# A change to a kernel

A Trainium2 kernel in raw Bass. Each change is traced through the code before it is run; then its result is given, and at the end why.

## The inputs

From the reference program:

~~~python
D_MODEL = 1024
BATCH = 1
SEQ = 256
DEPTH = 2
CHUNK = 64
RMS_EPS = 1e-6
CONV_WIDTH = D_MODEL // 2
SHORT_CONV_K = 3
SB_HEADS = 8
SB_HEAD_DIM = 64
SB_WIDTH = SB_HEADS * SB_HEAD_DIM
Q_BLOCK = 128
EVEN_PROJ = 3 * CONV_WIDTH + 3 * SB_WIDTH
EVEN_MIX = CONV_WIDTH + SB_WIDTH
D_INNER = 2 * D_MODEL
SSM_HEAD_DIM = 64
SSM_HEADS = D_INNER // SSM_HEAD_DIM
SSM_GROUPS = 8
SSM_HPG = SSM_HEADS // SSM_GROUPS
SSM_STATE = 128
SSM_CONV_K = 4
SSM_CONV_DIM = D_INNER + 2 * SSM_GROUPS * SSM_STATE
ODD_PROJ = D_INNER + SSM_CONV_DIM + SSM_HEADS
N_EXPERT_GROUPS = 4
EXPERTS_PER_GROUP = 8
N_EXPERTS = N_EXPERT_GROUPS * EXPERTS_PER_GROUP
TOP_K_EXPERT = 2
EXPERT_FF = 512
MOE_BLOCK = 256
kernel_name = 'hybrid_conv_stickbreak_ssd_hmoe'
~~~

The reference program's inputs, by name, type and shape:

~~~text
x: float32 [1, 256, 1024]
even_w_in: float32 [1, 1024, 3072]
even_conv_w: float32 [1, 3, 512]
even_w_out: float32 [1, 1024, 1024]
odd_in_proj: float32 [1, 1024, 6176]
odd_conv_w: float32 [1, 4, 4096]
odd_conv_b: float32 [1, 4096]
odd_dt_bias: float32 [1, 32]
odd_a_log: float32 [1, 32]
odd_d_skip: float32 [1, 32]
odd_norm_w: float32 [1, 2048]
odd_out_proj: float32 [1, 2048, 1024]
norm_mix: float32 [2, 1024]
norm_ffn: float32 [2, 1024]
router_g_w: float32 [2, 1024, 4]
router_g_b: float32 [2, 4]
router_e_w: float32 [2, 4, 1024, 8]
router_e_b: float32 [2, 4, 8]
expert_w_gate: float32 [2, 32, 1024, 512]
expert_w_up: float32 [2, 32, 1024, 512]
expert_w_down: float32 [2, 32, 512, 1024]
final_norm: float32 [1024]
~~~

## The kernel

This version passes the check below. Parts that the changes do not touch are left out, as marked.

~~~python
from contextlib import ExitStack
import concourse.bass as bass
from concourse import mybir
F32 = mybir.dt.float32
BF16 = mybir.dt.bfloat16
I32 = mybir.dt.int32
ALU = mybir.AluOpType
ACT = mybir.ActivationFunctionType
AX = mybir.AxisListType.X
P = 128
D = 1024
KC = D // P
TT = 2
SEQ = TT * P
# ... lines 15 to 18 left out
HEADS = 32
XB0, BB0, CB0 = 2048, 4096, 5120
DT0 = 6144
NE = 32
NG = 4
EPG = 8
FF = 512
QUAD = 4
CAP = 32
LOOP = range(2, 7)
SLOT = [0, 1, 2, 0, 1, 2, 0, 1] + [2, 0, 1, 0] * len(LOOP) + [1, 2, 0, 1]
DSLOT = [0, 1, 2, 3, 4, 0, 1, 2] + [4, 0, 1, 2] * len(LOOP) + [4, 0, 1, 3]
# ... lines 31 to 35 left out
LISTED = 8
FAR = 1000
OV_AT = 27
# ... lines 39 to 44 stand in the diff
EPS = 1e-6
BIG = 1.0e30
STEEP = 2.0 ** 80
APART = 2.0 ** 120
ds = bass.ds
PARAMS = (("conv", P), ("vec", 60), ("dskip", HEADS // 2), ("nffn", 2 * KC), ("rbias", 2 * (NG + NE)),
          ("wr", 2 * KC * (NG + NE + 1)), ("dtb", HEADS), ("alog", HEADS), ("wdt", KC * HEADS))
def uses(slots, s, n):
    return slots[:n].count(s)
def gu_loads(l, e):
    s = SLOT[e]
    n = uses(SLOT, s, e + 1)
    pieces = ((5, 3) if n == 1 else (6, 5))[s] if s < 2 else (3, 1)[l]
    earlier = uses(SLOT, s, NE) + (6, 5, 3)[s] if l else 0
# ... lines 59 to 69 left out
x_in0 x_in1 x_in2 x_in3 x_tok0 x_tok1 par_in fnorm_in out_stored
consts_pool
c0_in c1_in c2_in wo_in
gu_in0 gu_in1 gu_in2 dn_in0 dn_in1 dn_in2 dn_in3 dn_in3b dn_in4
dve_chain act_chain pool_chain ovf_chain
z_abs x_sq x_row x_hnt wr_done
sq_part ssq  tok_t hs_done res_in gu_res cnt_done ss_done ss_copied ss_t row_done row_copied hn_in raw_in bc0_norm
wv_in0 wv_in0b wv_in0c wv_in0d wv_in1 wqk_in0 wqk_in0b wqk_in1 wcg_in wout_in
v_done v_copied qk_done qk_copied gch_done hid_copied ch_done conv_done gb_done gb_used eo
sum_sq mean_sq rstd h_part y_ready
z_done z_copied z_log att_in att_exp att_t att_copied av_done av_copied oproj
dt_pre dt_ln dt_a cum_done cum_used alog_exp
z1_done z1_exp z1_silu x1_done x1_tap x1_conv x1_exp x1_silu bc_done bc_tap bc_conv bc_exp bc_silu
# ... lines 83 to 88 stand in the diff
def trunk_program(nc, x, x_cols, e_v, e_qk, e_ch, e_gb, e_out, o_z, o_x, o_bc, o_out, params_in,
                  expert_w_in, expert_w_down, final_norm, out):
    with ExitStack() as ctx:
# ... lines 92 to 95 left out
        S = {n: ctx.enter_context(nc.semaphore(n)) for n in SEMS}
# ... lines 97 to 100 left out
        def chunks(first, n):
            return front[:, NORM + CHUNK * first:NORM + CHUNK * (first + n)]
# ... lines 103 to 106 left out
        hsq = hs[:, :, :, :].rearrange("p t k m -> p (t k m)").rearrange("p (k s) -> p k s", k=KC)
        hnT = sb("hnT", [P, KC, SEQ])
        w_gu = [chunks(1, 4), chunks(5, 4)]
        w_dn = [sb(f"w_dn{s}", [P, FF // P, D]) for s in range(2)]
        w_dn4 = sb("w_dn4", [P, FF // P, D])
        w_x = sb("w_x", [P, 4, 2 * D])
# ... lines 113 to 130 left out
        esum = sb("esum", [P, NG + NE + 1])
# ... lines 132 to 141 left out
        def param(name):
            first = sum(n for _, n in PARAMS[:[a for a, _ in PARAMS].index(name)])
# ... lines 144 to 148 left out
        wdt = param("wdt").rearrange("p (k n) -> p k n", k=KC)
# ... lines 150 to 156 left out
        XDN = ARENA - FF // P * D
# ... lines 158 to 160 left out
        dn_rows = [[w_dn[i][:, j, :] for j in range(FF // P)] for i in range(3)]
        dn_rows.append([hn_flat[:, 0:D], hn_flat[:, D:], arena[:, DN3:DN3 + D], arena[:, DN3 + D:XDN]])
        dn_rows.append([w_dn4[:, j, :] for j in range(FF // P)])
        dn3_parts = [a.rearrange("p (j n) -> p j n", n=D) for a in (hn_flat, arena[:, DN3:XDN])]
# ... lines 165 to 200 left out
        raw = arena[:, 0:KC * SEQ].rearrange("p (k s) -> p k s", k=KC)
        dsR = sq[0:HEADS + 1, 0, :]
        ms, rg, rt = take(SEQ), take(SEQ), take(SEQ)
        csT = rt[0:HEADS, :]
        dtv, dta, csn = (take(TT, HEADS) for _ in range(3))
        w0 = take(HEADS)
# ... lines 207 to 210 left out
        PG = take(2 * SEQ, rows=NE)
        quad_slots = take(TT, QUAD * CAP)
        xs = take(KC, QUAD * CAP)
        o_iota = take(NE)
        yq = take(QUAD, 256)
# ... lines 216 to 221 stand in the diff
        o_slot = take(1)
        ov_first = take(OV_LIST)
        ov_cum, ov_ids, ov_base = take(NE), take(OV_LIST), take(OV_LIST)
        o_eg, o_hT = o_prod[:, 0, :], o_prod[:, 1, :]
# ... lines 226 to 231 left out
        def take_route(*shape, rows=P):
# ... lines 233 to 235 left out
            v = arena[0:rows, first_used[0]:first_used[0] + n]
# ... lines 237 to 240 left out
        lg = lower[:, 0:TT * (NG + NE)].rearrange("p (t e) -> p t e", t=TT)
# ... lines 242 to 249 left out
        def norm_parts():
            return [(t, i) for t in range(TT) for i in range(2)]
        sums = st[:, 0:4, :].rearrange("p a t -> p (a t)").rearrange("p (t a) -> p t a", t=TT)
        fnorm = w_x[:, 1, 0:D]
        y_out = w_c[0][:, :, :, :].rearrange("p k a b -> p (k a b)").rearrange("p (t d) -> p t d", t=TT)
        acc = ps("acc", [P, 4, 512])
        pa, pb, wa, wb = (ps(n, [P, 512]) for n in ("pa", "pb", "wa", "wb"))
        BANKS = [pa, pb, wa, wb]
        TOK = [pa, pb, wa, pa]
        pa2, pb2 = (b[:, :].rearrange("p (a b) -> p a b", a=2) for b in (pa, pb))
        def sums_of(t, i):
            return acc[:, 2 * i:2 * i + 2, SEQ * t:SEQ * t + SEQ]
        xz = [(pb, pa)[g % 2] for g in range(ODD_UNITS)]
        bcs = [pb if g and g % 2 == 0 else pa for g in range(ODD_UNITS)]
        xz2, bcs2 = ([b[:, :].rearrange("p (a b) -> p a b", a=2) for b in banks] for banks in (xz, bcs))
        B_ps = pb
        o_B = pa
        XG = pb[:, :].rearrange("p (k s) -> p k s", k=KC // 2)
# ... lines 268 to 274 stand in the diff
        cs_d = nc.dram_tensor("cs_rows", (HEADS, SEQ), F32, kind="Internal").ap()
        block = ctx.enter_context(nc.Block())
        @block.sync
        def _(sp_):
# ... lines 279 to 294 left out
            def expert_part(l, e, part, after=None, which=None, half=None):
                if after is not None:
                    sp_.wait_ge(S["dn_done" if part == 2 else "gu_done"], after + 1)
# ... lines 298 to 301 left out
                w = (expert_w_in, None, expert_w_down)[part][l, ds(e if which is None else which, 1), :, :]
# ... lines 303 to 307 left out
                s, rows = DSLOT[e], w.rearrange("a (p j) n -> p (a j) n", p=P)
                if s == 4:
                    sp_.dma_start(w_dn4[:, :, :], rows).then_inc(S["dn_in4"], 16)
# ... lines 311 to 319 stand in the diff
                                      ).then_inc((S["dn_in3"], S["dn_in3b"])[i], 16)
            def rows_in(l, e, dst, k0, k1, sem):
                sp_.dma_start(dst, expert_w_in[l, e][:, 2 * FF * k0:2 * FF * k1]).then_inc(S[sem], 16)
            def late_rows(l, e, k0, k1, sem):
                rows_in(l, e, (late3, late4)[e - 3][:, 2 * FF * k0:2 * FF * k1], k0, k1, sem)
            def half_page(l, e, half):
                k0, k1 = KC // 2 * half, KC // 2 * half + KC // 2
                s = SLOT[e]
                rows_in(l, e, w_gu[s][:, 2 * FF * k0:2 * FF * k1], k0, k1, ("gu_in0", "gu_in1", "gu_in2")[s])
            def overflow_weights(l):
# ... lines 330 to 332 left out
                with sp_.If(k0 < k1):
                    sp_.wait_ge(S["dn_done"], NE * l + OV_AT + 1)
# ... lines 335 to 347 left out
            def expert_stream(l):
# ... lines 349 to 352 left out
                for n, (e, k0, k1) in enumerate(((3, 4, 5), (3, 5, 6), (3, 6, 8), (4, 0, 1), (4, 2, 4), (4, 4, 6), (4, 6, 8))):
# ... lines 354 to 356 left out
                for e in range(PRE, NE - 2):
                    which = expert_at(l, e)
                    for part in (2, 0):
                        expert_part(l, e, part, NE * l + previous(DSLOT if part == 2 else SLOT, e), which)
# ... lines 361 to 368 left out
            def late_params():
                sp_.dma_start(params[:, :], params_in).then_inc(S["par_in"], 16)
            for n in range(KC // 2):
                c = slice(NORM + 2 * SEQ * n if n else 0, NORM + 2 * SEQ * (n + 1))
                sp_.dma_start(front[:, c], x_cols[:, c]).then_inc(S[("x_in0", "x_in1", "x_in2", "x_in3")[n]], 16)
                half, k = divmod(2 * n, KC // 2)
                sp_.dma_start(we_v[:, 0, 2 * n:2 * n + 2, :], e_v[0, half][:, k:k + 2, :]
                              ).then_inc(S[("wv_in0", "wv_in0b", "wv_in0c", "wv_in0d")[n]], 16)
# ... lines 377 to 380 left out
            for half in range(2):
                k = slice(KC // 2 * half, KC // 2 * half + KC // 2)
                sp_.dma_start(we_v[:, 1, k, :], e_v[1, half]).then_inc(S["wv_in1"], 16)
# ... lines 384 to 460 left out
            sp_.wait_ge(S["dn_in3b"], 2 * uses(DSLOT, 3, NE) * 16)
            sp_.dma_start(fnorm, final_norm.partition_broadcast(P)).then_inc(S["fnorm_in"], 16)
            for t, i, sem, n in ((0, 0, "sum_sq", 5), (0, 1, "y_ready", 3), (1, 0, "sum_sq", 6), (1, 1, "y_ready", 4)):
# ... lines 464 to 501 left out
        def _(act):
            chain = Chain(act, S["act_chain"])
            def af(*a, **k):
                return nc.scalar.activation(*a, **k)
# ... lines 506 to 511 left out
            def route_squares(l):
                for n, (k0, k1) in enumerate(PIECES):
                    act.wait_ge(S["h_part"], 9 * l + n + 1)
                    af(hsq[:, k0:k1, :], resT[:, k0:k1, :], ACT.Square).then_inc(S["sq_part"], 1)
# ... lines 516 to 519 left out
            def tokens(l):
# ... lines 521 to 523 left out
                if l:
                    for half in range(2):
                        act.wait_ge(S["tok_t"], 4 + 2 * half + 2)
# ... lines 527 to 548 left out
            def even_v(i, bank):
# ... lines 550 to 556 left out
                af(vA[:, :, 256 * i:256 * i + 256], bank, ACT.Copy).then_inc(S["v_copied"], 1)
            def even_qk(u, bank):
                act.wait_ge(S["qk_done"], u + 1)
                af(qS[u % 2], bank[:, 0, :], ACT.Copy, scale=HD ** -0.5)
                af(kS[u % 2], bank[:, 1, :], ACT.Copy).then_inc(S["qk_copied"], 1)
            def even_hid(u, bank):
# ... lines 563 to 565 left out
                af(hidS, bank[:, 1, :], ACT.Copy).then_inc(S["hid_copied"], 1)
# ... lines 567 to 582 left out
            def even_attention_out(u):
                act.wait_ge(S["av_done"], u + 1)
                af(mixA[:, EVEN_UNITS + u, :], acc[:, 2 + u % 2, 0:SEQ], ACT.Copy).then_inc(S["av_copied"], 1)
# ... lines 586 to 610 left out
            def outputs_of(l, e):
                q, j = divmod(e, QUAD)
                act.wait_ge(S["dn_done"], NE * l + e + 1)
                if j == 0:
                    act.wait_ge(S["comb_part"], q * 4 + (NE * l + 4))
                for c in range(4):
                    r = slice(32 * c, 32 * c + 32)
                    ins = af(yq[r, (c + j) % 4, :], Y_ps[r, :], ACT.Copy)
                ins.then_inc(S["y_copied"], 1)
            def overflow(k):
                act.wait_ge(S["ov_gu"], k + 1)
                af(o_eg, GU[0][:, 0, :], ACT.Exp, scale=-1.0).then_inc(S["ov_act"], 1)
                act.wait_ge(S["ov_dn"], k + 1)
                af(o_y, Y_ps, ACT.Copy).then_inc(S["ov_act"], 1)
            def output_alone(l, e):
# ... lines 626 to 632 stand in the diff
                act.wait_ge(S["route_d"], l + 1)
                af(ee[:, :, 0:5], dd[:, :, 0:5], ACT.Exp, scale=1.0 / STEEP).then_inc(S["route_e"], 1)
                for e in range(NE):
                    E = NE * l + e
                    if e == 1:
                        act.wait_ge(S["pos_t"], l + 1)
                        af(PG, pb[0:NE, :], ACT.Copy).then_inc(S["pg_done"], 1)
# ... lines 640 to 643 left out
                    if 0 < e <= ALONE:
                        outputs_of(l, e - 1)
                    if e == NE - 3:
                        output_alone(l, e - 1)
                        output_alone(l, e)
                    if e == NE - 1:
                        output_alone(l, e - 1)
# ... lines 651 to 653 left out
                    if e == WIDE + 1:
                        act.wait_ge(S["w_dn"], l + 1)
                        af(o_y, Y_ps, ACT.Copy).then_inc(S["w_act"], 1)
                    if e == OV_AT + 1:
                        act.wait_ge(S["table_done"], l + 1)
                        k0 = act.value_load(table[0:1, l:l + 1], min_val=0, max_val=OV_LIST)
                        k1 = act.value_load(table[0:1, l + 1:l + 2], min_val=0, max_val=OV_LIST)
# ... lines 661 to 667 stand in the diff
                return af(e, e, ACT.Exp, scale=-1.0)
            def odd_z(g):
                act.wait_ge(S["z1_done"], g + 1)
                chain.link(af(ez, xz2[g], ACT.Exp, scale=-1.0))
                sigmoid(ez).then_inc(S["z1_exp"], 1)
            def first_tap(src, tiles):
                for j, tile in enumerate(tiles):
# ... lines 675 to 697 left out
                act.wait_ge(S["seg_done"], g + 1)
                af(decay, decay, ACT.Exp).then_inc(S["decay_done"], 1)
            def odd_rstd(g):
# ... lines 701 to 709 stand in the diff
            act.wait_ge(S["ss_done"], 1)
            af(dsR, wb[0:HEADS + 1, 0:SEQ], ACT.Copy).then_inc(S["ss_copied"], 1)
            act.wait_ge(S["ss_t"], 1)
            row_rstd(token_rows(wa)[:, :, HEADS])
            act.wait_ge(S["par_in"], 16)
# ... lines 715 to 720 left out
            af(rg, wb[:, SEQ:], ACT.Copy).then_inc(S["row_copied"], 1)
            odd_bc_tap(0)
            act.wait_ge(S["cum_done"], 1)
            af(csT[:, :], wa[0:HEADS, 0:SEQ], ACT.Copy).then_inc(S["cs_copied"], 1)
# ... lines 725 to 730 left out
            for g in range(ODD_UNITS):
# ... lines 732 to 739 left out
                if more:
                    odd_bc(g + 1)
# ... lines 742 to 751 stand in the diff
                act.wait_ge(S["y_ready"], t + 1)
                act.wait_ge(S["rstd"], TT + NORMS - 1 + t)
                af(y_out[:, t, 0:512], y_out[:, t, 0:512], ACT.Copy, scale=st[:, 4, t:t + 1]).then_inc(S["sum_sq"], 1)
        @block.vector
        def _(dve):
# ... lines 757 to 765 left out
            def residual_mixer(l):
                def residual(n):
                    k0, k1 = PIECES[n]
                    dve.wait_ge(S["eo"], 5 * l + n + 1)
                    v.tensor_tensor(resT[:, k0:k1, :], resT[:, k0:k1, :],
                                    acc[:, :, :].rearrange("p b (k s) -> p (b k) s", k=2)[:, k0:k1, :], ALU.add
                                    ).then_inc(S["h_part"], 1)
                def add_squares(n, a, m):
                    dve.wait_ge(S["sq_part"], 9 * l + n + 1)
                    if n > 1:
                        dve.wait_ge(S["ssq"], 5 * l + (n - 1 if n < 4 else n))
                    v.tensor_tensor(hsq[:, a, :], hsq[:, a, :], hsq[:, m, :], ALU.add).then_inc(S["ssq"], 1)
                def fold():
                    dve.wait_ge(S["ssq"], 5 * l + 3)
                    v.tensor_tensor(hsq[:, 0, :], hsq[:, 0, :], hsq[:, 1, :], ALU.add).then_inc(S["ssq"], 1)
                residual(0)
                residual(1)
                add_squares(1, slice(0, 2), slice(2, 4))
# ... lines 784 to 786 left out
                if l:
                    residual(4)
                    add_squares(3, slice(0, 2), slice(6, 8))
                    fold()
                else:
                    add_squares(3, slice(0, 2), slice(6, 8))
# ... lines 793 to 810 left out
            v.tensor_scalar(slot_id2[:, :], slot_id[:, :], float(CAP), None, ALU.add).then_inc(S["comb_part"], 4)
# ... lines 812 to 864 left out
            dve.wait_ge(S["par_in"], 16)
# ... lines 866 to 1008 left out
            def gathered(q, l, half):
                dve.wait_ge(S["gath_done"], PARTS * l + FIRST + 2 * (q - 1) + half + 1)
# ... lines 1011 to 1019 left out
            def slot_gates(q, e, l, b):
                dve.wait_ge(S["b_done"], e + (NE * l + 1))
                if b == 0:
                    dve.wait_ge(S["comb_part"], q * 4 + (NE * l + 4))
                link(v.tensor_scalar(G4[b], B_ps[:, 0:SEQ], slot_id[:, :], None, ALU.is_equal))
                v.tensor_tensor(G4[b], G4[b], B_ps[:, SEQ:], ALU.mult).then_inc(S["g4_done"], 1)
# ... lines 1026 to 1041 left out
            def second_product(l):
# ... lines 1043 to 1047 left out
                v.transpose(out=o_hT, in_=every_fourth(o_eg)).then_inc(S["w_vec"], 1)
            def overflow(k, l):
# ... lines 1050 to 1067 left out
                v.transpose(out=o_hT, in_=every_fourth(o_eg)).then_inc(S["ov_vec"], 1)
                assert oc.n == 9
            def moe(l):
                route(l)
                swap_columns(l)
                for e in range(NE):
# ... lines 1074 to 1087 left out
                    if E:
                        dve.wait_ge(S["ht_done"], E)
                    v.tensor_tensor(hb, eg, GU[e % 2][:, 1, :], ALU.mult).then_inc(S["h_done"], 1)
                    dve.wait_ge(S["h_done"], E + 1)
                    if E:
                        dve.wait_ge(S["dn_done"], E - (e == NE - 1))
                    v.transpose(out=o_hT if e == NE - 1 else hT, in_=every_fourth(hb)).then_inc(S["ht_done"], 1)
# ... lines 1095 to 1120 left out
                    if e in (LISTED + 1, LISTED + 2):
                        overflow_pairs(l, e - LISTED - 1)
                    if e == LISTED + 3:
# ... lines 1124 to 1139 stand in the diff
            moe(0)
            dve.wait_ge(S["ss_t"], 1)
            ds2 = wa[:, 0:64 * TT].rearrange("p (t b) -> p t b", t=TT)
            dve.wait_ge(S["rstd"], TT + 2)
            for t in range(TT):
                ins = v.scalar_tensor_tensor(dtv[:, t, :], ds2[:, t, 0:HEADS], st[:, 4, t:t + 1], dtb[:, :],
                                             ALU.mult, ALU.add)
# ... lines 1147 to 1153 stand in the diff
                dve.wait_ge(S["z1_exp"], g + 1)
                v.tensor_tensor(sz, ez, xz2[g], ALU.mult).then_inc(S["z1_silu"], 1)
            def taps(src, tiles):
                for m in (1, 2, 3):
                    for j, tile in enumerate(tiles):
# ... lines 1159 to 1180 left out
            link(v.tensor_tensor(dta, dtv, w0.unsqueeze(1).to_broadcast([P, TT, HEADS]), ALU.mult))
# ... lines 1182 to 1188 left out
            cum = wb[:, 0:TT * HEADS].rearrange("p (t n) -> p t n", t=TT)
# ... lines 1190 to 1192 left out
            def odd_segments(g):
                dve.wait_ge(S["csr_in"], 16 * (g + 1))
                for b, (d, first) in enumerate(((decay0, 0), (decay1, P))):
# ... lines 1196 to 1229 left out
            def odd_mean(g):
                dve.wait_ge(S["yss_done"], g + 1)
                v.tensor_scalar(ms, wb[:, 0:SEQ], 1.0 / 256, EPS, ALU.mult, ALU.add).then_inc(S["yms_done"], 1)
# ... lines 1233 to 1265 left out
            odd_mix(ODD_UNITS - 1)
            raise_diagonal(FAR)
# ... lines 1268 to 1276 stand in the diff
                v.tensor_tensor(y_out[:, t, 0:512].rearrange("p (b n) -> p b n", b=2), sums_of(t, 0),
                                fnorm[:, 0:512].rearrange("p (b n) -> p b n", b=2), ALU.mult
                                ).then_inc(S["y_ready"], 1)
            def normed(t):
                dve.wait_ge(S["rstd"], TT + NORMS - 1 + t)
                v.scalar_tensor_tensor(y_out[:, t, 512:].rearrange("p (b n) -> p b n", b=2), sums_of(t, 1),
# ... lines 1283 to 1292 stand in the diff
            normed(1)
        @block.tensor
        def _(pe):
            mm = nc.tensor.matmul
            def warm(n):
                for i in range(n):
                    mm(pa[:, :], zero_bf[:, :], zero_row, start=True, stop=True, skip_group_check=True)
            def project(dst, w, j, src=hnT):
                for k in range(KC):
                    ins = mm(dst, w[:, k, j, :], src[:, k, :], start=(k == 0), stop=(k == KC - 1))
                return ins
            def logits_of(l, n):
                pe.wait_ge(S["h_part"], 9 * l + n + 1)
                for k in range(*PIECES[n]):
                    for t in range(TT):
                        mm(wb[:, 64 * t:64 * t + NG + NE + 1], resT[:, k, P * t:P * t + P], wr[:, l, k, :],
                           start=(k == 0 and t == 0), stop=False, skip_group_check=True)
            def square_sum(a, last=False):
                for t in range(TT):
                    ins = mm(wb[:, 64 * t:64 * t + NG + NE + 1], a[:, P * t:P * t + P], esum[:, :],
                             start=False, stop=last, skip_group_check=True)
                return ins
            def out_project(m, u):
# ... lines 1316 to 1322 left out
                for n, (k0, k1) in enumerate(PIECES if last else ((0, KC),)):
                    if n == len(PIECES) - 1:
                        pe.wait_ge(S["h_part"], 9 + 3)
                    for k in range(k0, k1):
                        b, i = divmod(k, 2)
                        for j in range(2):
                            ins = mm(acc[:, b, 256 * i:256 * i + 256], w[:, j, 256 * b + P * i:256 * b + P * i + P],
                                     m[:, j, :], start=(u == 0 and i == 0 and j == 0), stop=False, skip_group_check=True)
# ... lines 1331 to 1342 left out
            def even_v(i, bank, between=None):
                if i == 0:
                    for k in range(KC):
                        if k % 2 == 0:
                            pe.wait_ge(S[("wv_in0", "wv_in0b", "wv_in0c", "wv_in0d")[k // 2]], 16)
# ... lines 1348 to 1405 left out
            def even_values(u):
# ... lines 1407 to 1410 left out
                for hh in range(2):
# ... lines 1412 to 1414 left out
                    ins = mm(o[:, P:SEQ], vA[:, 1, c], attT[:, hh, SEQ:], start=False, stop=True,
                             skip_group_check=True)
                ins.then_inc(S["av_done"], 1)
            def even_out():
# ... lines 1419 to 1421 left out
                for n, (k0, k1) in enumerate(PIECES):
                    if n == len(PIECES) - 1:
                        pe.wait_ge(S["h_part"], 3)
# ... lines 1425 to 1469 left out
            def route(l):
                logits_of(l, 4)
                pe.wait_ge(S["sq_part"], 9 * l + 5)
# ... lines 1473 to 1475 left out
                square_sum(hsq[:, 0, :], last=True).then_inc(S["logits"], 1)
                if l:
                    for half in range(2):
                        for t in range(TT):
                            for j in range(4):
                                first = SEQ * t + P * (j % 2)
# ... lines 1482 to 1485 left out
                    for i in range(3):
                        ins = mm(wa[:, :], zero_bf[:, :], zero_row, start=True, stop=True,
                                 skip_group_check=True)
# ... lines 1489 to 1504 left out
                mm(wa[:, 0:2 * NE], upper[:, :], mask.rearrange("p t e -> p (t e)"), start=True, stop=False,
                   skip_group_check=True)
# ... lines 1507 to 1509 left out
                mm(wb[:, 0:NE], ones[:, :], mask[:, 1, :], start=False, stop=True).then_inc(S["cnt_done"], 1)
# ... lines 1511 to 1516 left out
            def rows_of(e, l):
                pe.wait_ge(S["prep_sel"], NE * l + e + 1)
                if l or not isinstance(e, int) or e:
                    pe.wait_ge(S["g4_done"], NE * l + e)
                mm(B_ps[:, :], sel, PG, start=True, stop=True).then_inc(S["b_done"], 1)
            def gather_quad(q, l):
                pe.wait_ge(S["quad_sel"], NE // QUAD * l + q + 1)
                pe.wait_ge(S["g4_done"], QUAD * q + (NE * l - 1))
# ... lines 1525 to 1553 left out
            def gate_up(xb, c0, w, gu, quad_in=None, ks=range(KC), half_sem=None):
                for k in ks:
                    if quad_in is not None and k == 0:
# ... lines 1557 to 1560 left out
                    if half_sem is not None and k in (1, 3, 5):
                        ins.then_inc(half_sem, 1)
                return ins
            def first_gate_up(l):
# ... lines 1565 to 1567 left out
                for part in range(FIRST):
# ... lines 1569 to 1573 left out
                        ins = gate_up(xs, 0, page_of(0), GU[0], ks=(1,))
                    else:
                        ins = gate_up(xs, 0, page_of(0), GU[0], ks=(2 * part, 2 * part + 1))
# ... lines 1577 to 1586 stand in the diff
                        b = (c + turn) % 4
# ... lines 1588 to 1593 stand in the diff
                        half = slice(P * i, P * i + P)
                        a, m = (G4[b][:, half], yq[:, b, :]) if l else (yq[:, b, half], G4[b])
                        ins = mm(acc[:, b, 256 * i:256 * i + 256], a, m, start=False, stop=False, skip_group_check=True)
                    ins.then_inc(S["comb_part"], 1)
            def combine(l, g4, y):
                for i in range(2):
                    for c in range(4):
                        r, half = slice(32 * c, 32 * c + 32), slice(P * i, P * i + P)
                        a, m = (g4[r, half], y[r, :]) if l else (y[r, half], g4[r, :])
                        ins = mm(acc[:, c, 256 * i:256 * i + 256], a, m,
                                 start=False, stop=False, skip_group_check=True, tile_position=(32 * c, 0))
                return ins
            def overflow(k, l):
# ... lines 1607 to 1616 left out
                down(o_hT, dn_rows[OV_DSLOT]).then_inc(S["ov_dn"], 1)
                pe.wait_ge(S["ov_act"], k * 2 + 2)
                combine(l, o_G4, o_y).then_inc(S["ov_done"], 1)
            def second_rows(l):
                pe.wait_ge(S["w_vec"], 3 * l + 1)
                pe.wait_ge(S["ht_done"], NE * l + WIDE - 1)
                mm(o_B[:, :], o_sel, PG, start=True, stop=True)
                pe.wait_ge(S["g4_done"], NE * l + WIDE)
# ... lines 1625 to 1630 left out
            def second_down(l):
                pe.wait_ge(S["y_copied"], NE * l + WIDE + 1)
                pe.wait_ge(S["w_vec"], 3 * l + 3)
                down(o_hT, dn_rows[DSLOT[WIDE]]).then_inc(S["w_dn"], 1)
# ... lines 1635 to 1637 left out
            def sum_alone(l, e):
                pe.wait_ge(S["y_copied"], NE * l + e + 1)
                pe.wait_ge(S["g4_done"], NE * l + e + 1)
                combine(l, G4[e - ALONE], yq[:, e - ALONE, :]).then_inc(S["comb_part"], 1)
            def down_of(l, e):
                s = DSLOT[e]
                loads = uses(DSLOT, s, NE) * l + uses(DSLOT, s, e + 1)
# ... lines 1645 to 1654 stand in the diff
            def middle_quad(l, q):
                for j in range(QUAD):
                    e, first, before = QUAD * q + j, QUAD * LOOP[0] + j, QUAD * LOOP[0] + j - 1
                    s, d = SLOT[first], DSLOT[before]
                    each = SLOT[QUAD * LOOP[0]:QUAD * LOOP[0] + QUAD].count(s)
                    pe.wait_ge((S["gu_in0"], S["gu_in1"], S["gu_in2"])[s],
                               16 * each * q + 16 * (gu_loads(l, first) - each * LOOP[0]))
                    gate_up(xs, CAP * j, gu_cols(s), GU[j % 2],
                            2 * q + (PARTS * l + FIRST) if j == 0 else None).then_inc(S["gu_done"], 1)
                    loads = uses(DSLOT, d, NE) * l + uses(DSLOT, d, before + 1) - LOOP[0]
                    pe.wait_ge((S["dn_in0"], S["dn_in1"], S["dn_in2"], S["dn_in3"], S["dn_in4"])[d], 16 * q + 16 * loads)
                    pe.wait_ge(S["ht_done"], QUAD * q + (NE * l + j))
                    pe.wait_ge(S["y_copied"], QUAD * q + (NE * l + j - 1))
                    down(hT, dn_rows[d], turn=(j - 1) % QUAD).then_inc(S["dn_done"], 1)
# ... lines 1669 to 1673 left out
            def combine_of(l, q):
                pe.wait_ge(S["y_copied"], NE * l + QUAD * q + QUAD)
                pe.wait_ge(S["g4_done"], NE * l + QUAD * q + QUAD)
                combine_quad(l)
            def moe(l):
                route(l)
                for e in range(NE):
                    q, j = divmod(e, QUAD)
                    if q in LOOP:
# ... lines 1683 to 1685 left out
                        continue
# ... lines 1687 to 1703 left out
                    if e and e != NE - 2:
                        down_of(l, e - 1)
# ... lines 1706 to 1717 left out
                    if e == NE - 3:
                        down_of(l, e)
                    if e in (NE - 3, NE - 2):
                        rows_of(e + 1, l)
                        sum_alone(l, e - 1)
                    if e == NE - 2:
                        warm(6)
# ... lines 1725 to 1730 left out
                    if e == OV_AT + 1:
                        pe.wait_ge(S["table_done"], l + 1)
                        k0 = pe.value_load(table[0:1, l:l + 1], min_val=0, max_val=OV_LIST)
                        k1 = pe.value_load(table[0:1, l + 1:l + 2], min_val=0, max_val=OV_LIST)
                        with pe.If(k0 < k1):
# ... lines 1736 to 1745 stand in the diff
                if g == 1:
                    pe.wait_ge(S["bc_conv"], 1)
# ... lines 1748 to 1761 left out
            def raw_bc(j, ks):
                for k in ks:
# ... lines 1764 to 1778 stand in the diff
            pe.wait_ge(S["ss_copied"], 1)
            for t in range(TT):
                ins = nc.tensor.transpose(wa[:, 64 * t:64 * t + HEADS + 1], dsR[:, P * t:P * t + P],
                                          ident[0:HEADS + 1, 0:HEADS + 1])
# ... lines 1783 to 1785 left out
            for t in range(TT):
                ins = mm(wb[:, SEQ + P * t:SEQ + P * t + P], st[:, 4, t:t + 1].to_broadcast([P, P]), ident[:, :],
# ... lines 1788 to 1792 left out
            for k in range(KC):
                pe.wait_ge(S["hn_in"], k + 1)
                mm(pb[:, 0:SEQ], w_c[1][:, k, 0, :], hnT[:, k, :], start=(k == 0), stop=(k == KC - 1))
            pe.wait_ge(S["dt_a"], 1)
            pe.wait_ge(S["row_copied"], 1)
            mm(wb[:, 0:2 * HEADS], upper[:, :], dta.rearrange("p t n -> p (t n)"), start=True, stop=False,
               skip_group_check=True)
            mm(wb[:, HEADS:2 * HEADS], ones[:, :], dta[:, 0, :], start=False, stop=True, skip_group_check=True)
            mm(wa[0:HEADS, P:SEQ], dta[:, 1, :], upper[:, :], start=True, stop=False, skip_group_check=True)
            mm(wa[0:HEADS, P:SEQ], dta[:, 0, :], ones[:, :], start=False, stop=True, skip_group_check=True)
            mm(wa[0:HEADS, 0:P], dta[:, 0, :], upper[:, :], start=True, stop=True, skip_group_check=True
               ).then_inc(S["cum_done"], 1)
            project(pb[:, SEQ:], w_c[1], 1).then_inc(S["x1_done"], 1)
            odd_bc(1)
            def odd_scores(g):
# ... lines 1808 to 1817 left out
                for t in range(TT):
                    for j in range(2):
                        ins = nc.tensor.transpose(wb[:, 256 * t + P * j:256 * t + P * j + P],
# ... lines 1821 to 1830 left out
            def odd_ss(g):
                pe.wait_ge(S["yz_done"], g + 1)
                mm(wb[:, 0:SEQ], ones[:, :], sq[:, 0, :], start=True, stop=True).then_inc(S["yss_done"], 1)
# ... lines 1834 to 1875 left out
def small_pages(a):
    import numpy as _np
    def rows(*parts):
# ... lines 1879 to 1920 left out
~~~

## The check

Each version is built for the chip and then run in the instruction-level simulator with its race detector on. The run must end, and the outputs must be finite and agree with the reference within bounds. A version can fail by a data race, a semaphore race, a deadlock, NaN or inf, wrong values, a read of memory that it has not written, or a refusal by the build. The simulator fills memory that was never written with NaN and refuses most reads of bytes that still belong to an earlier tile. The race detector takes semaphore waits and drains, with what follows from them, as order. Queue order serves between TensorE's matmuls and transposes, except in the row-tile case below; on another engine it does not order a compute instruction's write after an earlier compute instruction's read, whatever the distance. It also counts as data races, when nothing orders them, two engines on one PSUM bank and 32-partition quadrant, reads included; two matmuls from different row tiles of one tiling mode into one bank and quadrant; and two Pool instructions in which different Q7 cores both read or both write the same 16 partitions, the cores being counted from each operand's start partition. A wait on an engine's compute instruction covers its earlier compute instructions. Most reads of SBUF or PSUM bytes last written under another tensor's name are refused, padding included.

## Change 1, to the kernel above

~~~diff
--- before.py
+++ after.py
@@ -39,6 +39,7 @@
 OV_SLOT, OV_DSLOT = SLOT[OV_AT], DSLOT[OV_AT]
 OV_LIST = 32
 ALONE = NE - QUAD
+SQUARED = (1, 0, 3, 2)
 NORMS = 5
 PIECES = ((0, 2), (2, 4), (4, 5), (6, 8), (5, 6))
 MAXB = SEQ // CAP
@@ -83,6 +84,7 @@
 cs_copied cs_out csr_in seg_done decay_done cb_done xst_done xdt_done y_done yz_done yss_done yms_done yguess mix1_done
 logits route_d route_e mask_done ranks table_done pos_t pg_done
 gu_half prep_sel quad_sel b_done g4_done gath_done xs_done gu_done gexp h_done ht_done dn_done y_copied comb_part
+dn_half y_half comb_half
 order_done w_vec w_act w_b w_gu w_dn w_done
 ov_in ov_vec ov_act ov_b ov_gu ov_dn ov_done
 """.split()
@@ -216,6 +218,7 @@
         G4 = [take(SEQ) for _ in range(QUAD)]
         sixth0 = arena[:, 2 * CHUNK:2 * CHUNK + 2 * FF]
         last0 = arena[:, CHUNK:2 * CHUNK]
+        y_halves = [yq[:, QUAD - 1, 0:P], yq[:, QUAD - 1, P:]]
         sel = take(P, rows=NE)
         o_S, o_G4, o_xs = take(TT, CAP), take(SEQ), take(KC, CAP)
         o_prod = take(2, P)
@@ -268,7 +271,8 @@
         XG2 = wa[:, :].rearrange("p (k s) -> p k s", k=KC // 2)
         XG1 = pa[:, :].rearrange("p (k s) -> p k s", k=KC // 2)
         o_XG = pb[:, 0:256].rearrange("p (k s) -> p k s", k=KC)
-        Y_ps, Y_last = wb[:, 256:512], pb[:, 256:512]
+        Y_ps = wb[:, 256:512]
+        Y_halves = [wb[:, 256:384], pb[:, 256:384]]
         GU = [b[:, 0:256].rearrange("p (g n) -> p g n", g=2) for b in (wa, pa)]
         h_d = x[0].rearrange("(t p) d -> p t d", p=P)
         out_d = out[0].rearrange("(t p) d -> p t d", p=P)
@@ -311,9 +315,11 @@
                 elif s < 3:
                     sp_.dma_start(w_dn[s][:, :, :], rows).then_inc((S["dn_in0"], S["dn_in1"], S["dn_in2"])[s], 16)
                 elif e == NE - 1:
-                    sp_.dma_start(dn3_parts[0], rows[:, 0:2, :]).then_inc(S["dn_in3"], 16)
-                    sp_.dma_start(dn3_parts[1][:, 0:1, :], rows[:, 2:3, :]).then_inc(S["dn_in3b"], 16)
-                    sp_.dma_start(dn3_parts[1][:, 1:2, :], rows[:, 3:4, :]).then_inc(S["wv_in0b"], 16)
+                    for n in range(2):
+                        c = slice(D // 2 * n, D // 2 * n + D // 2)
+                        for i in range(2):
+                            sp_.dma_start(dn3_parts[i][:, :, c], rows[:, 2 * i:2 * i + 2, c]).then_inc(
+                                S[("dn_in3", "dn_in3b", "wv_in0b", "wv_in0c")[2 * n + i]], 16)
                 else:
                     for i in range(2) if half is None else (half,):
                         sp_.dma_start(dn3_parts[i], rows[:, 2 * i:2 * i + 2, :]
@@ -626,7 +632,13 @@
                 act.wait_ge(S["dn_done"], NE * l + e + 1)
                 if e == ALONE:
                     act.wait_ge(S["comb_part"], ALONE + (NE * l + 4))
-                af(yq[:, e - ALONE, :], Y_last if e == NE - 1 else Y_ps, ACT.Copy).then_inc(S["y_copied"], 1)
+                af(yq[:, e - ALONE, :], Y_ps, ACT.Copy).then_inc(S["y_copied"], 1)
+            def last_first_half(l):
+                act.wait_ge(S["dn_half"], l + 1)
+                af(y_halves[0], Y_halves[0], ACT.Copy).then_inc(S["y_half"], 1)
+            def last_second_half(l):
+                act.wait_ge(S["dn_done"], NE * l + NE)
+                af(y_halves[1], Y_halves[1], ACT.Copy).then_inc(S["y_copied"], 1)
             def moe(l):
                 route_squares(l)
                 tokens(l)
@@ -661,7 +673,7 @@
                         with act.If(k0 < k1):
                             with act.Fori(k0, k1) as k:
                                 overflow(k)
-                output_alone(l, NE - 1)
+                last_first_half(l)
             moe(0)
             def sigmoid(e):
                 chain.link(af(e, e, ACT.Ln, bias=one_c[:, :]))
@@ -701,9 +713,12 @@
                 act.wait_ge(S["yms_done"], g + 1)
                 chain.link(af(rg, ms, ACT.Ln))
                 af(rg, rg, ACT.Exp, scale=-0.5).then_inc(S["yguess"], 1)
-            act.wait_ge(S["comb_part"], NE + 4)
-            for b in (2, 3, 0, 1):
-                if b < 2:
+            act.wait_ge(S["comb_half"], 1)
+            for b in SQUARED:
+                if b == 3:
+                    last_second_half(0)
+                    act.wait_ge(S["comb_part"], NE + 4)
+                if b % 2 == 0:
                     act.wait_ge(S["raw_in"], b + 1)
                 af(hsq[:, 2 * b:2 * b + 2, :], acc[:, b, :].rearrange("p (k s) -> p k s", k=2), ACT.Square
                    ).then_inc(S["sq_part"], 1)
@@ -742,10 +757,12 @@
                     odd_decay(g + 1)
             odd_rstd(ODD_UNITS - 1)
             moe(1)
-            act.wait_ge(S["comb_part"], 2 * NE + 4)
-            for t, i in norm_parts():
-                if t and i == 0:
-                    act.wait_ge(S["y_ready"], 1)
+            act.wait_ge(S["comb_half"], 2)
+            for t, i in ((0, 0), (1, 0), (0, 1), (1, 1)):
+                if (t, i) == (1, 0):
+                    last_second_half(1)
+                if (t, i) == (0, 1):
+                    act.wait_ge(S["comb_part"], 2 * NE + 4)
                 af(squares[:, t, 512 * i:512 * i + 512].rearrange("p (b n) -> p b n", b=2), sums_of(t, i),
                    ACT.Square, accum_out=sums[:, t, i:i + 1]).then_inc(S["sum_sq"], 1)
             for t in range(TT):
@@ -1124,16 +1141,18 @@
                         overflow_list(l)
                     if e == WIDE - 2:
                         second_select(l)
-                dve.wait_ge(S["comb_part"], NE * (l + 1) + 4)
                 if l == 0:
+                    dve.wait_ge(S["comb_half"], 1)
                     for c in range(4):
-                        if c > 1:
-                            dve.wait_ge(S["sq_part"], 5 + c - 1)
+                        if c == 2:
+                            dve.wait_ge(S["comb_part"], NE + 4)
+                        if c % 2:
+                            dve.wait_ge(S["sq_part"], 5 + c)
                         for k in (2 * c, 2 * c + 1):
                             ins = v.tensor_scalar(raw[:, k, :], acc[:, c, SEQ * (k % 2):SEQ * (k % 2) + SEQ],
                                                   norm_w[:, 1, k:k + 1], None, ALU.mult)
                         ins.then_inc(S["raw_in"], 1)
-                    for n, c in enumerate((2, 3, 0, 1)):
+                    for n, c in enumerate(SQUARED):
                         dve.wait_ge(S["sq_part"], 5 + n + 1)
                         v.tensor_copy(resT[:, 2 * c:2 * c + 2, :], acc[:, c, :].rearrange("p (t n) -> p t n", t=2)
                                       ).then_inc(S["h_part"], 1)
@@ -1147,7 +1166,7 @@
             ins.then_inc(S["dt_pre"], 1)
             dve.wait_ge(S["row_done"], 1)
             for k in range(KC):
-                dve.wait_ge(S["h_part"], 5 + (k // 2 + 2) % 4 + 1)
+                dve.wait_ge(S["h_part"], 5 + SQUARED.index(k // 2) + 1)
                 v.scalar_tensor_tensor(hnT[:, k, :], resT[:, k, :], norm_w[:, 1, k:k + 1], wb[:, SEQ:],
                                        ALU.mult, ALU.mult).then_inc(S["hn_in"], 1)
             def odd_z(g):
@@ -1268,9 +1287,9 @@
             residual_mixer(1)
             moe(1)
             def mean_square(t):
-                dve.wait_ge(S["sum_sq"], 2 * t + 1)
+                dve.wait_ge(S["sum_sq"], t + 1)
                 link(v.tensor_scalar(sums[:, t, 2:3], sums[:, t, 0:1], 1.0 / D, EPS, ALU.mult, ALU.add))
-                dve.wait_ge(S["sum_sq"], 2 * t + 2)
+                dve.wait_ge(S["sum_sq"], t + 3)
                 v.scalar_tensor_tensor(st[:, 5, t:t + 1], sums[:, t, 1:2], 1.0 / D, sums[:, t, 2:3], ALU.mult, ALU.add
                                        ).then_inc(S["mean_sq"], 1)
             def weighted(t):
@@ -1283,10 +1302,9 @@
                                        st[:, 4, t:t + 1], fnorm[:, 512:].rearrange("p (b n) -> p b n", b=2),
                                        ALU.mult, ALU.mult).then_inc(S["y_ready"], 1)
             dve.wait_ge(S["fnorm_in"], 16)
-            dve.wait_ge(S["sum_sq"], 1)
+            dve.wait_ge(S["sum_sq"], 2)
             weighted(0)
             mean_square(0)
-            dve.wait_ge(S["sum_sq"], 3)
             weighted(1)
             mean_square(1)
             normed(0)
@@ -1577,10 +1595,8 @@
                     if part < FIRST - 1:
                         ins.then_inc(S["gu_half"], 1)
                 ins.then_inc(S["gu_done"], 1)
-            def down(ht, rows, turn=0, y=Y_ps, half_in=None, last_in=None):
+            def down(ht, rows, turn=0, y=Y_ps, half_in=None):
                 for j in range(4):
-                    if last_in is not None and j == 3:
-                        pe.wait_ge(S["wv_in0b"], last_in)
                     if half_in is not None and j == 2:
                         pe.wait_ge(S["dn_in3b"], half_in)
                     for c in range(4):
@@ -1588,6 +1604,56 @@
                         ins = mm(y[32 * c:32 * c + 32, :], ht[:, 32 * j:32 * j + 32],
                                  rows[j][:, 256 * b:256 * b + 256], start=(j == 0), stop=(j == 3))
                 return ins
+            def last_down(l, n):
+                for j in range(4):
+                    if j == 0 and n:
+                        pe.wait_ge(S["wv_in0b"], 16 * l + 32)
+                    if j == 2:
+                        if n:
+                            pe.wait_ge(S["wv_in0c"], 16 * l + 32)
+                        else:
+                            pe.wait_ge(S["dn_in3b"], 16 * uses(DSLOT, 3, NE) * (l + 1))
+                    for c in range(4):
+                        first = D // 2 * n + P * c
+                        ins = mm(Y_halves[n][32 * c:32 * c + 32, :], o_hT[:, 32 * j:32 * j + 32],
+                                 dn_rows[3][j][:, first:first + P], start=(j == 0), stop=(j == 3))
+                return ins
+            def last_combine(l, n):
+                g4, y = G4[QUAD - 1], y_halves[n]
+                for i in range(2):
+                    for c in range(4):
+                        r, b, half = slice(32 * c, 32 * c + 32), 2 * n + c // 2, slice(P * i, P * i + P)
+                        if l:
+                            dst, a, m = acc[:, b, 256 * i + P * (c % 2):256 * i + P * (c % 2) + P], g4[r, half], y[r, :]
+                        elif i:
+                            continue
+                        else:
+                            dst, a, m = acc[:, b, 256 * (c % 2):256 * (c % 2) + 256], y[r, :], g4[r, :]
+                        ins = mm(dst, a, m, start=False, stop=False, skip_group_check=True, tile_position=(32 * c, 0))
+                return ins
+            def dt_and_squares(n):
+                b = SQUARED[n]
+                pe.wait_ge(S["raw_in"], n + 1)
+                for k in (2 * n, 2 * n + 1):
+                    mm(wb[0:HEADS, 0:SEQ], wdt[:, k, :], raw[:, k, :], start=(k == 0), stop=(k == KC - 1))
+                pe.wait_ge(S["sq_part"], 5 + n + 1)
+                for k in (2 * b, 2 * b + 1):
+                    ins = mm(wb[HEADS:HEADS + 1, 0:SEQ], esum[:, NG + NE:], hsq[:, k, :],
+                             start=(k == 2 * SQUARED[0]), stop=(k == 2 * SQUARED[3] + 1))
+                return ins
+            def last_expert(l):
+                pe.wait_ge(S["dn_in3"], 16 * uses(DSLOT, 3, NE) * (l + 1))
+                pe.wait_ge(S["ht_done"], NE * l + NE)
+                pe.wait_ge(S["g4_done"], NE * l + NE)
+                last_down(l, 0).then_inc(S["dn_half"], 1)
+                pe.wait_ge(S["y_half"], l + 1)
+                last_combine(l, 0).then_inc(S["comb_half"], 1)
+                last_down(l, 1).then_inc(S["dn_done"], 1)
+                if l == 0:
+                    pe.wait_ge(S["par_in"], 16)
+                    dt_and_squares(0)
+                pe.wait_ge(S["y_copied"], NE * l + NE)
+                last_combine(l, 1).then_inc(S["comb_part"], 1)
             def combine_quad(l):
                 for b in range(4):
                     for i in range(2):
@@ -1645,10 +1711,6 @@
                 pe.wait_ge((S["dn_in0"], S["dn_in1"], S["dn_in2"], S["dn_in3"], S["dn_in4"])[s], loads * 16)
                 half_in = loads * 16 if s == 3 else None
                 pe.wait_ge(S["ht_done"], NE * l + e + 1)
-                if e == NE - 1:
-                    pe.wait_ge(S["g4_done"], NE * (l + 1))
-                    down(o_hT, dn_rows[s], y=Y_last, half_in=half_in, last_in=16 * l + 32).then_inc(S["dn_done"], 1)
-                    return
                 if NE * l + e:
                     pe.wait_ge(S["y_copied"], NE * l + e)
                 down(hT, dn_rows[s], turn=e % QUAD if e < ALONE else 0, half_in=half_in).then_inc(S["dn_done"], 1)
@@ -1736,10 +1798,7 @@
                             with pe.Fori(k0, k1) as k:
                                 overflow(k, l)
                 sum_alone(l, NE - 2)
-                down_of(l, NE - 1)
-                sum_alone(l, NE - 1)
-                if l == 0:
-                    warm(4)
+                last_expert(l)
             moe(0)
             def odd_bc(g):
                 pe.wait_ge(S["c2_in"], g * 16 + 16)
@@ -1764,15 +1823,8 @@
                     ins = mm(pa[:, SEQ * j:SEQ * j + SEQ], w_c[2][:, k, j, :], raw[:, k, :],
                              start=(k == 0), stop=(k == KC - 1))
                 return ins
-            pe.wait_ge(S["par_in"], 16)
-            for n, b in enumerate((2, 3, 0, 1)):
-                pe.wait_ge(S["raw_in"], n + 1)
-                for k in (2 * n, 2 * n + 1):
-                    mm(wb[0:HEADS, 0:SEQ], wdt[:, k, :], raw[:, k, :], start=(k == 0), stop=(k == KC - 1))
-                pe.wait_ge(S["sq_part"], 5 + n + 1)
-                for k in (2 * b, 2 * b + 1):
-                    ins = mm(wb[HEADS:HEADS + 1, 0:SEQ], esum[:, NG + NE:], hsq[:, k, :],
-                             start=(k == 4), stop=(k == 3))
+            for n in (1, 2, 3):
+                ins = dt_and_squares(n)
             ins.then_inc(S["ss_done"], 1)
             pe.wait_ge(S["c2_in"], 16)
             raw_bc(0, (0, 1))
~~~

### Trace

1. Hunks, in order.
- `SQUARED = (1, 0, 3, 2)`: new bank order.
- New semaphores `dn_half`, `y_half`, `comb_half`.
- `y_halves`: the two 128-column halves of `yq[:, 3, :]`.
- `Y_last` goes; `Y_halves` = `wb[:, 256:384]`, `pb[:, 256:384]`.
- SP: expert 31's down weights become four DMAs by column half, on `dn_in3`, `dn_in3b`, `wv_in0b`, `wv_in0c`.
- ACT: `output_alone` reads only `Y_ps`; new `last_first_half`, `last_second_half`.
- ACT `moe` ends with `last_first_half`.
- ACT squares of `acc` in `SQUARED` order, after `comb_half`.
- ACT final squares reordered.
- DVE `raw` and `resT` copies: new waits and order.
- DVE `h_part` index by `SQUARED.index`.
- DVE `mean_square` waits on `sum_sq`.
- DVE `weighted` waits on `sum_sq`.
- PE `down` loses `last_in`; new `last_down`, `last_combine`, `dt_and_squares`, `last_expert`.
- `down_of` loses its last-expert branch.
- PE `moe` ends with `last_expert`; `warm(4)` goes.
- The `dt` loop becomes `dt_and_squares(1..3)`.

2. DMAs. `dn3_parts[i][:, :, c]` is [128, 2, 512], as is `rows[:, 2i:2i+2, c]`. `dn_in3` and `dn_in3b` each still get one 16. `wv_in0c` gets 16 from `we_v`, then 32 and 48, equal to `16 * l + 32`. `last_down(l, 0)` reads columns 0..511: rows 0,1 behind `dn_in3`, rows 2,3 behind `dn_in3b` at `j == 2`. n=1 reads 512..1023 behind `wv_in0b` and `wv_in0c`. Each semaphore has one DMA in flight from this branch. PE waits `wv_in0c >= 16` in `even_v`. Whether the new increment is ordered after that wait rests on SP's waits in `expert_part`, and the lines for experts 30 and 31 are left out.

3. `last_down`. Outputs are `Y_halves[n][32c:32c+32, :]`, 128 columns, with `start=(j == 0)` per quadrant. The Trainium skill, "PSUM — Partial Sum Buffer", states that a first matmul clears bits over bank × written quadrants, so the four groups stay independent. All use K=128, one row tile. Does n=0 overwrite `wb[:, 256:384]` while ACT copies expert 30's `Y_ps`? `sum_alone(l, 30)` just before waits `y_copied >= 32l + 31`, which is that copy. For `pb`, the wait `g4_done >= NE*l + NE` covers DVE's last read of `B_ps`.

4. `y_halves[0]`. ACT writes it after `dn_half`, which fires after PE's earlier matmuls. The same page states that matmuls start and complete in program order, so earlier combines reading `yq[:, 3, :]` are done. `last_combine(l, 0)` reads it after `y_half >= l + 1`. `y_halves[1]` is written after `dn_done >= 32l + 32` and read after `y_copied >= 32l + 32`. Both are views of `yq`, same name. `dn_done`, `y_copied` and `comb_part` each keep one increment for expert 31.

5. `last_combine` values. `y[32c:32c+32, :]` holds features `512n + 128c` onward. For l=0, `acc[:, b, 256i:]` holds feature chunk k = 2b + i; the new destination has b = 2n + c//2, i = c%2, so k = 4n + c, which matches. For l=1, bank b holds features 256b.., token tile i at 256i; offset `P*(c%2)` gives feature 256b + 128(c%2) = 512n + 128c. The arithmetic agrees with `down`.

6. `last_combine` banks. The old `combine` pairs row tile c with bank c: `acc[:, c, ...]` with `tile_position=(32 * c, 0)`, so each row tile owns a bank. The new loop, n=0, l=0, i=0:
- c=0: rows 0..31, tile (0,0), bank 0, columns 0..255, output partitions 0..127.
- c=1: rows 32..63, tile (32,0), bank `0 + 1 // 2` = 0, columns 256..511, partitions 0..127.
- c=2: tile (64,0), bank 1. c=3: tile (96,0), bank 1.
The stationary operand `y[r, :]` is [32, 128], so every matmul writes all four quadrants, and all four have the same 32-row tiling. Does anything separate c=0 from c=1? The loop body holds only the `mm`; the one wait, `y_half`, stands before the call, and `then_inc` is on the last matmul only. Queue order does not serve across row tiles in the check, and the PSUM page says different row tiles cannot access one bank at the same time and software must synchronise them. Disjoint columns do not help, as the unit is bank × quadrant. Two matmuls from different row tiles write bank 0 unordered, on every schedule; banks 1, 2, 3 repeat it, and l=1 too.

7. Reachability. Up to that point PE waits `dn_in3`, `ht_done`, `g4_done`, `dn_in3b`, as before, then `y_half`, given by ACT after `dn_half`. ACT's previous work is `output_alone(l, 30)`, unchanged. No cycle precedes step 6.

8. ACT and DVE on `acc`, l=0. After `comb_half`, ACT reads bank 1 (`sq_part` 6) while DVE reads bank 0 (`raw_in` 1). DVE c=1 waits `sq_part >= 6`. ACT b=0 waits `raw_in >= 1`, gives 7. ACT b=3 follows `comb_part >= 36`, gives 8; DVE c=2 follows the same count on bank 2, gives `raw_in` 3. DVE c=3 waits 8; ACT b=2 waits `raw_in >= 3`, gives 9. Copies wait 6..9 in `SQUARED` order. Each bank has one engine at a time.

9. Deadlock check there. PE `dt_and_squares(0)` waits `raw_in >= 1` and `sq_part >= 6`, both needing only `comb_half`. `last_second_half(0)` needs `dn_done` 32, issued earlier. `comb_part` 36 then follows. The chain completes.

10. `dt_and_squares` in `wb`. ACT's read of `Y_halves[0]` is covered by `y_half`. Partitions 0..31 and partition 32 are separate quadrants. The first square matmul has k=2 with `start` at `2 * SQUARED[0]` = 2; the last has k=5. `h_part` for k: banks 1,0,3,2 give 6,7,8,9, matching the index.

11. Final stage. `sum_sq` 1..4 are (0,0),(1,0),(0,1),(1,1). `weighted(t)` reads banks 0,1 after `sum_sq >= 2`, so the removed `y_ready` wait has no ACT read left to guard. `mean_square(t)` waits t+1 and t+3, its two sums. `normed(0)` follows the wait for 4, so banks 2,3 are free. ACT reads banks 0,1 after `comb_half` 2 while PE writes `pb` and banks 2,3.

12. Weighing. Counts, values and cross-engine bank use close in steps 2 to 5 and 8 to 11. The fault of step 6 is certain: `last_combine(0, 0)` issues row tiles 0 and 32 into `acc` bank 0 with no wait between them, and it is reached without a hang. The forecast is a data race, a PSUM bank conflict across row tiles.

Verdict before the run: it fails with a data race (chance of passing: 5 in 100).

### Result

The version failed with a data race.

~~~text
PsumBankConflict: PSUM bank conflict (core 0): PE WRITE(acc) and the earlier PE WRITE(acc) both use PSUM bank 0, partitions 0-31, and nothing orders them: the earlier instruction is PE instruction #2226 and engine PE is only synchronized with PE instructions through #2225. PSUM collision: two Tensor Engine matmuls from different row tiles (stationary operands at SBUF partitions 0 and 32, tiling mode 32x128) write the same PSUM bank quadrant (partitions 0-127 and 0-127) without ordering. The PE array runs different row tiles of one tiling mode concurrently; on trn2 this is NRT error 1004 (PSUM_COLLISION) at 4 or more fp32 columns per matmul and silently wrong sums at 1-2 columns.
Prior Instruction I-7068 :  PE Matmult wait:S[y_half]>=1 out=[dt.float32@acc_set:[[2048, 128], [1, 256]]] in=[dt.float32@arena_set+3840:[[11392, 32], [1, 256]], dt.float32@arena_set+2816:[[11392, 32], [1, 128]]] start_tensor_calc=False stop_tensor_calc=False tile_size=(32, 128) tile_position=(0, 0) 
Current Instruction I-7069 :  PE Matmult out=[dt.float32@acc_set+256:[[2048, 128], [1, 256]]] in=[dt.float32@arena_set+368384:[[11392, 32], [1, 256]], dt.float32@arena_set+367360:[[11392, 32], [1, 128]]] start_tensor_calc=False stop_tensor_calc=False tile_size=(32, 128) tile_position=(32, 0) 
~~~

## Trying a fix

Step 6 found this: PE #2226 and the next matmul are `last_combine`'s c=0 and c=1, row tiles 0 and 32, both into `acc` bank 0. The repair must give every row tile its own bank: chunks of 256 columns, tiles 2n and 2n+1.

~~~diff
--- before.py
+++ after.py
@@ -219,5 +219,5 @@
         sixth0 = arena[:, 2 * CHUNK:2 * CHUNK + 2 * FF]
         last0 = arena[:, CHUNK:2 * CHUNK]
-        y_halves = [yq[:, QUAD - 1, 0:P], yq[:, QUAD - 1, P:]]
+        y_halves = [yq[0:64, QUAD - 1, :], yq[64:P, QUAD - 1, :]]
         sel = take(P, rows=NE)
         o_S, o_G4, o_xs = take(TT, CAP), take(SEQ), take(KC, CAP)
@@ -273,5 +273,5 @@
         o_XG = pb[:, 0:256].rearrange("p (k s) -> p k s", k=KC)
         Y_ps = wb[:, 256:512]
-        Y_halves = [wb[:, 256:384], pb[:, 256:384]]
+        Y_halves = [wb[:, 256:512], pb[:, 256:512]]
         GU = [b[:, 0:256].rearrange("p (g n) -> p g n", g=2) for b in (wa, pa)]
         h_d = x[0].rearrange("(t p) d -> p t d", p=P)
@@ -636,8 +636,8 @@
             def last_first_half(l):
                 act.wait_ge(S["dn_half"], l + 1)
-                af(y_halves[0], Y_halves[0], ACT.Copy).then_inc(S["y_half"], 1)
+                af(y_halves[0], Y_halves[0][0:64, :], ACT.Copy).then_inc(S["y_half"], 1)
             def last_second_half(l):
                 act.wait_ge(S["dn_done"], NE * l + NE)
-                af(y_halves[1], Y_halves[1], ACT.Copy).then_inc(S["y_copied"], 1)
+                af(y_halves[1], Y_halves[1][64:P, :], ACT.Copy).then_inc(S["y_copied"], 1)
             def moe(l):
                 route_squares(l)
@@ -1614,22 +1614,10 @@
                         else:
                             pe.wait_ge(S["dn_in3b"], 16 * uses(DSLOT, 3, NE) * (l + 1))
-                    for c in range(4):
-                        first = D // 2 * n + P * c
+                    for c in (2 * n, 2 * n + 1):
                         ins = mm(Y_halves[n][32 * c:32 * c + 32, :], o_hT[:, 32 * j:32 * j + 32],
-                                 dn_rows[3][j][:, first:first + P], start=(j == 0), stop=(j == 3))
+                                 dn_rows[3][j][:, 256 * c:256 * c + 256], start=(j == 0), stop=(j == 3))
                 return ins
             def last_combine(l, n):
-                g4, y = G4[QUAD - 1], y_halves[n]
-                for i in range(2):
-                    for c in range(4):
-                        r, b, half = slice(32 * c, 32 * c + 32), 2 * n + c // 2, slice(P * i, P * i + P)
-                        if l:
-                            dst, a, m = acc[:, b, 256 * i + P * (c % 2):256 * i + P * (c % 2) + P], g4[r, half], y[r, :]
-                        elif i:
-                            continue
-                        else:
-                            dst, a, m = acc[:, b, 256 * (c % 2):256 * (c % 2) + 256], y[r, :], g4[r, :]
-                        ins = mm(dst, a, m, start=False, stop=False, skip_group_check=True, tile_position=(32 * c, 0))
-                return ins
+                return combine(l, G4[QUAD - 1], yq[:, QUAD - 1, :], (2 * n, 2 * n + 1))
             def dt_and_squares(n):
                 b = SQUARED[n]
@@ -1662,7 +1650,7 @@
                         ins = mm(acc[:, b, 256 * i:256 * i + 256], a, m, start=False, stop=False, skip_group_check=True)
                     ins.then_inc(S["comb_part"], 1)
-            def combine(l, g4, y):
+            def combine(l, g4, y, tiles=range(4)):
                 for i in range(2):
-                    for c in range(4):
+                    for c in tiles:
                         r, half = slice(32 * c, 32 * c + 32), slice(P * i, P * i + P)
                         a, m = (g4[r, half], y[r, :]) if l else (y[r, half], g4[r, :])
~~~

Row tile c again writes only `acc` bank c, as in `sum_alone`, so no two row tiles share a bank. Half 0 still fills columns 0 to 511 and banks 0 and 1, and every semaphore count stays. The new slices cover partitions 0 to 63 and 64 to 127 of the existing `yq`, so space does not grow. The remaining risks are a left-out alias under the early squares and the left-out order for `wv_in0c`; a pass is likely. Chance of passing: 79 in 100.

The patched version passed the check.

The run confirms that the row-tile conflict is gone and that no other fault shows in the simulator; the patched version was not run on a chip. The patch cures the fault and keeps the two halves, the four DMAs and the early squares. Each `last_down` step now issues two 256-column products instead of four of 128. "The repair must give every row tile its own bank" overstates: a semaphore wait between the two would also order them.

## Why change 1 failed

The rule comes from the check and from the Trainium skill, "PSUM — Partial Sum Buffer": matmuls from different row tiles of one tiling mode may not write one bank and quadrant unordered, whatever the columns. Before the change `combine` was protected by `acc[:, c, ...]`, which pairs each row tile with a bank of its own.

A chip would be harmed: that page reports error 1004 at 4 or more fp32 columns per matmul, and the two that the run reports have 256.

The trace in hindsight. Step 6 decided it, and the failing run stopped at the first pair that it names.

Step 2 left open how the new `wv_in0c` increment is ordered, though step 12 counts step 2 as closed. The patched version keeps the four DMAs and PE's wait for `16 * l + 32`, and its pass shows that the check finds no race there; the left-out SP lines that order it are still not shown. The waits of steps 8, 9 and 11 are unchanged in the patched version, so its pass bears on them too. Step 5's column mapping was replaced by the patch, so no run tested its values, and step 6's repeats in banks 1 to 3 and at l=1 were never reached.

To carry over. When a change remaps the PSUM destination of row-tiled matmuls (`tile_position=(32 * c, 0)`), list the bank and quadrants for every row tile: matmuls from two row tiles of one tiling mode that share a bank and quadrant must be ordered by semaphore waits or a drain, even at disjoint columns.
